# A change to a kernel

A Trainium2 kernel in raw Bass. Each change is traced through the code before it is run; then its result is given, and at the end why.

## The inputs

From the reference program:

~~~python
D_MODEL = 1024
BATCH = 1
SEQ = 256
DEPTH = 1
HEAD_DIM = 64
N_BRANCH = 4
BRANCH_WIDTH = D_MODEL // 2
SWA_HEADS = BRANCH_WIDTH // HEAD_DIM
SWA_KV_HEADS = SWA_HEADS // 4
SWA_WINDOW = 128
SWA_BLOCK = 128
CONV_CH = BRANCH_WIDTH
CONV_WIDTH = 31
FOX_HEADS = BRANCH_WIDTH // HEAD_DIM
FOX_QBLOCK = 128
FOX_FGATE_BIAS = 3.0
MOBA_HEADS = BRANCH_WIDTH // HEAD_DIM
MOBA_BLOCK = 256
MOBA_TOPK = 3
MOBA_QCHUNK = 128
D_FF = 2816
FFN_CONV_WIDTH = 3
REL_BUCKETS = 32
REL_MAX_DIST = 128
N_BIAS_HEADS = SWA_HEADS + MOBA_HEADS
EPS = 1e-6
NEG = -1e30
IN_SIZES = (
    SWA_HEADS * HEAD_DIM, SWA_KV_HEADS * HEAD_DIM, SWA_KV_HEADS * HEAD_DIM,
    2 * CONV_CH,
    FOX_HEADS * HEAD_DIM, FOX_HEADS * HEAD_DIM, FOX_HEADS * HEAD_DIM, FOX_HEADS,
    MOBA_HEADS * HEAD_DIM, MOBA_HEADS * HEAD_DIM, MOBA_HEADS * HEAD_DIM,
    N_BRANCH * D_MODEL,
)
D_IN = sum(IN_SIZES)
IN_SPLITS = tuple(int(s) for s in np.cumsum(IN_SIZES)[:-1])
CHUNK = 64
Q_BLOCK = 128
X_HEADS = 4
def setup_inputs(seed=0):
    out = dict(first_inputs(seed))
    for name, value in second_inputs(seed + 1).items():
        if name != "x":
            out[name + "_2"] = value
    return out
def setup_inputs(seed=0):
    import zlib
    import numpy as np
    out = dict(_drawn_inputs(seed))
    spreads = {}
    factors = {'sinks': 3.907,
     'lambda_k2_2': 3.256,
     'xattn_norm_g_2': 5.12,
     'mem_norm_g_2': 5.295,
     'b_gu_2': 47.185,
     'b_down_2': 54.216,
     'final_norm_g_2': 7.928,
     'ffn_norm_g_2': 6.332,
     'b_router_2': 8.0}
    for name, (base, spread) in spreads.items():
        noise = np.random.default_rng([zlib.crc32(name.encode()), seed]).standard_normal(out[name].shape)
        drawn = base * np.exp(spread * noise) if base else spread * noise
        out[name] = __import__('jax').numpy.asarray(drawn.astype(out[name].dtype))
    for name, factor in factors.items():
        out[name] = (out[name] * factor).astype(out[name].dtype)
    return out
~~~

## The kernel

This version passes the check below. Parts that the changes do not touch are left out, as marked.

~~~python
import math
from contextlib import ExitStack
import concourse.bass as bass
import numpy as np
from concourse import mybir
F32 = mybir.dt.float32
F32R = mybir.dt.float32r
I32 = mybir.dt.int32
ALU = mybir.AluOpType
ACT = mybir.ActivationFunctionType
AX = mybir.AxisListType
P = 128
S = 256
TT = S // P
D = 1024
KT = D // P
BR = D // 2
BT = BR // P
# ... lines 19 to 27 left out
EPS1, EPS2 = 1e-6, 1e-5
# ... lines 29 to 47 left out
SLOT = 2048
RING = 4
HIGHS = 3
# ... lines 51 to 63 left out
    half = ROT // 2
# ... lines 65 to 112 left out
class Done:
    def __init__(self, handle, by=1):
        self.handle, self.by, self.count, self.at = handle, by, 0, {}
    def step(self, *name):
        self.count += self.by
        if name:
            self.at[name] = self.count
        return self.handle, self.by
    def mark(self, *name):
        self.at[name] = self.count
    def last(self):
# ... lines 124 to 129 left out
    def wait_ge(self, done, value):
        if self.passed.get(done, 0) < value:
            self.passed[done] = value
            self.engine.wait_ge(done.handle, value)
class Banks:
# ... lines 135 to 138 left out
        self.idle, self.until = list(range(8)), [[] for _ in range(8)]
    def take(self, q, name, place=0):
        b = self.idle.pop(place)
        for done, step in self.until[b]:
            q.wait_ge(*done[step])
        self.of[name] = b
    def give(self, name, *until):
        b = self.of[name]
        self.until[b] = until
        self.idle.append(b)
class Split:
    def __init__(self, hi, lo):
        self.hi, self.lo = hi, lo
# ... lines 152 to 155 left out
def hybrid_moe_program(nc, a, out, const_cols):
    ctx = ExitStack()
    with ctx:
        def sem(name):
            return ctx.enter_context(nc.semaphore(name))
        pe, act, dve, pool = (Done(sem(n)) for n in ("pe_done", "act_done", "dve_done", "pool_done"))
# ... lines 162 to 173 left out
        def at(name, col, n, parts=P, dt=F32):
# ... lines 175 to 178 left out
        CONST, COLS = 0, -(-n_const // 8) * 8 + 64
        X = COLS + 4 * P
        H = X + KT * S
        HH = H + KT * S
        RSTD = HH + KT * S
# ... lines 184 to 189 left out
        const_sb = at("const_sb", CONST, n_const)
        cols_sb = at("cols_sb", COLS, 4 * P)
# ... lines 192 to 194 left out
        hs = Split(tiles(rounded("h_hi", HH, KT * S), KT), tiles(rounded("h_lo", H, KT * S), KT))
        rstd, mean_sb = at("rstd", RSTD, S), at("mean", RSTD + S, S)
# ... lines 197 to 200 left out
        banks = Banks()
        def bank(name):
            return bank_t[banks.of.get(name, 0)]
        sm_at = [SML]
        def small(name, n, parts=P, dt=F32):
            col = sm_at[0]
# ... lines 207 to 212 left out
        ident, ones = C("ident"), C("ones")
        rows = [
# ... lines 215 to 224 left out
        col_at, n_rows = {}, []
# ... lines 226 to 232 left out
        def col(name, i=0):
            return cols_sb[:, col_at[name] + i:col_at[name] + i + 1]
# ... lines 235 to 247 left out
        gain12, gain_sq = small("gain12", KT), small("gain_sq", KT)
# ... lines 249 to 256 left out
        YT = AR + 2560
        yt = tiles(at("yt", YT, 16 * S), 16)
# ... lines 259 to 268 left out
        def split_area(name, n, view):
            c = free[0]
            full = area(name, n)
# ... lines 272 to 278 left out
        KINDS = ("swa", "moba", "fox")
# ... lines 280 to 317 left out
        MIX = free[0]
        mix = tiles(area("mix", KT * S), KT)
        mix_s = Split(tiles(rounded("mix_hi", HH, KT * S), KT), tiles(rounded("mix_lo", MIX, KT * S), KT))
# ... lines 321 to 373 left out
        units, split_at = {}, {}
        def unit(name, transfers, split=True):
# ... lines 376 to 397 left out
        def memory_unit(i):
            columns(("ckv", i), w_ckv, i * 256)
        MIX_ORDER = (1, 0, 3, 2)
        for n in MIX_ORDER:
            for half in range(2):
                w_br, cs = a["w_br"][0, n], slice(half * 512, (half + 1) * 512)
# ... lines 404 to 447 left out
        high_r = [rounded(f"high{i}", HIGH0 + i * SLOT, SLOT) for i in range(HIGHS)]
        slot_of = {}
        def full_of(name):
            return slot_f[slot_of.get(name, "ring0")]
        def parts_of(name):
            return Split(high_r[split_at[name] % HIGHS], slot_r[slot_of.get(name, "ring0")])
        def landed(name):
            return slot_in[slot_of.get(name, "ring0")][("unit", name)]
# ... lines 456 to 466 left out
        YT_AT = {"swa": 0, "conv": 4, "fox": 8, "moba": 12}
# ... lines 468 to 489 left out
        def tensor_program(e):
            q = Waits(e)
            def matmul(o, lhs, rhs, start, stop):
                return e.matmul(o, lhs, rhs, start=start, stop=stop, skip_group_check=True)
# ... lines 494 to 497 left out
            def turn(name, src, ready, by):
                for i in range(4):
# ... lines 500 to 502 left out
                    for j in range(2):
                        for t in range(TT):
                            last = e.transpose(b[:, j * S + t * P:j * S + (t + 1) * P],
# ... lines 506 to 552 left out
            def memory_unit(i, between=None):
                if i < 4:
                    project(("ckv", i), ms, lambda k: pool["mem split", k], (act, ("ckv", i)), between=between)
                else:
                    project_tokens(("ckv", i), ms, lambda k: pool["mem split", k], (act, ("ckv", i)), between=between)
            q.wait_ge(*first_in["first"])
            turn("x", xin, lambda i: x_ins[i]["x"], lambda i: act if i % 2 else dve)
            def turn_rows(name, groups):
                banks.take(q, name)
                for t in groups:
                    r = n_rows[t]
                    q.wait_ge(*rows_ins[t]["rows"])
                    m = e.transpose(bank(name)[:, t * P:t * P + r], rows_sb[0:r, t * P:(t + 1) * P], ident[0:r, 0:r])
                m.then_inc(*pe.step(name))
                banks.give(name, (dve, name))
            turn_rows("cols", (0,))
            banks.take(q, "token norms")
            q.wait_ge(*dve["token norms"])
# ... lines 571 to 580 stand in the diff
                b = bank(name)
                w = Split(*(tiles(t, KT) for t in (parts_of(name).hi, parts_of(name).lo)))
                for k in range(KT):
                    q.wait_ge(*dve["lo", name, 2 * k // KT])
                    thrice(b[:, 0:S], w[:, k, 0:P], hs[:, k, :], k == 0, k == KT - 1)
                for t in range(TT):
                    for k in range(KT):
                        m = thrice(b[:, S + t * P:S + (t + 1) * P], hs[:, k, t * P:(t + 1) * P], w[:, k, P:2 * P], k == 0,
                                   k == KT - 1)
                m.then_inc(*pe.step(*name))
                banks.give(name, (dve, "ka"), (act, "va"))
            def forget_gate():
                banks.take(q, "forget")
                q.wait_ge(*dve["wfc split"])
# ... lines 595 to 603 left out
            q.wait_ge(*rest_in["rest"])
# ... lines 605 to 612 left out
            q.wait_ge(*dve["forget rows"])
# ... lines 614 to 622 left out
            def scores(n):
                for kind in KINDS:
                    banks.take(q, ("scores", kind, n))
                q.wait_ge(*act["qa", 1])
                q.wait_ge(*dve["ka"])
                q.wait_ge(*act["qd", 1])
                q.wait_ge(*dve["kd", 1])
                q.wait_ge(*act["qc", 1])
                q.wait_ge(*dve["kc", 1])
                for kind, i in ((SWA, 0), (MOBA, 0), (FOX, 0), (MOBA, 1), (SWA, 1), (FOX, 1)):
                    pair, r = n // 2, half_of(kind, n)
                    qt, kt = {SWA: (qa[r, pair, :], ka[r, :]), MOBA: (qd[r, pair, :], kd[r, pair, :]),
                              FOX: (qc[r, pair, :], kc[r, pair, :])}[kind]
                    b, c = bank(("scores", kind, n)), PARTS[i]
                    qs, ks = ((slice(128, 256), slice(0, 256)), (slice(0, 128), slice(0, 128)))[i]
                    m = matmul(b[:, c], qt[:, qs], kt[:, ks], True, True)
                    if i:
                        m.then_inc(*pe.step("scores", kind, n))
                        banks.give(("scores", kind, n), (dve, ("biased", kind, n)))
# ... lines 642 to 649 left out
            def values(n):
# ... lines 651 to 657 left out
                for kind, kb in ((SWA, 0), (MOBA, 0), (FOX, 0), (MOBA, 1), (SWA, 1), (FOX, 1)):
# ... lines 659 to 663 left out
                    if kb:
                        matmul(o[:, 128:256], v, prob[kind][:, 256:384], False, True).then_inc(*pe.step("values", kind, n))
                    else:
                        matmul(o, v, prob[kind][:, 0:256], True, False)
                for kind in KINDS:
                    if n % 2:
                        banks.give(("heads", kind, pair), (dve, ("heads", kind, pair)))
            def conv_norm(s):
                if s in (16, 17):
                    name = ("conv mean", "conv variance")[s - 16]
                    banks.take(q, name)
                    src = (conv, conv_sq)[s - 16]
                    q.wait_ge(*(dve["conv taps"], act["conv squares"])[s - 16])
                    for c in range(BT):
                        m = matmul(bank(name)[:, 0:S], ones, src[:, c, :], c == 0, c == BT - 1)
# ... lines 679 to 685 stand in the diff
                    turn_probs(("probs", kind, n), score[kind], dve["normed", kind, n])
                last = n == 7
# ... lines 688 to 693 stand in the diff
            def memory_step(i):
                if i == 0:
                    turn("mem", memx, lambda i: mem_in["mem"], lambda i: act if i % 2 else dve)
                if i == 1:
                    for j in range(4):
                        sums("mem_g", memn, j)
            step = 0
            for n in MIX_ORDER:
                for half in range(2):
                    name = ("br", n, half)
                    w = Split(*(tiles(t, BT) for t in (parts_of(name).hi, parts_of(name).lo)))
                    for jj in range(2):
                        mixed = ("mix", n, half, jj)
                        banks.take(q, mixed)
                        for j in range(2):
                            for k in range(BT):
                                q.wait_ge(*pool["branch split", n, k // 2])
# ... lines 711 to 765 left out
            for i in range(2):
                project(("upool", i), hs, h_of("attn_g"), (act, ("upool", i)))
                if i == 0:
                    banks.take(q, ("final_g", "sums"))
                    q.wait_ge(*pool["squares", "final_g"])
                    matmul(bank(("final_g", "sums"))[:, 0:S], ones, x_sq[:, 0, :], True, True).then_inc(*pe.step("sums", "final_g"))
                    banks.give(("final_g", "sums"), (act, ("root", "final_g")))
            for head in range(DIFF_H):
# ... lines 774 to 777 left out
                for c, qs, ks in ((PARTS[0], slice(128, 256), slice(0, 256)), (PARTS[1], slice(0, 128), slice(0, 128))):
                    for m in range(2):
                        name, r = ("dscores", head, m), slice(m * HD, (m + 1) * HD)
                        last = matmul(bank(name)[:, c], uq[r, head, qs], uk[r, head, ks], True, True)
                        if c is PARTS[1]:
                            last.then_inc(*pe.step(*name))
                            banks.give(name, (act, ("dexp", head, m)))
            for i in range(2):
                project_tokens(("uv", i), hs, h_of("attn_g"), (act, ("uv", i)))
            for head in range(DIFF_H):
                turn_probs(("dprobs", head), dscore[head], dve["difference", head])
            wp = full_of("wpool")[:, 0:BT * P].rearrange("p (g n) -> p g n", g=BT)
            q.wait_ge(*landed("wpool"))
            for g in range(BT):
# ... lines 792 to 798 stand in the diff
                banks.take(q, name)
                q.wait_ge(*act["uv", head // 2])
                q.wait_ge(*act["dprobs", head])
                v = [uv[:, kb, head * P:(head + 1) * P] for kb in range(2)]
                matmul(bank(name)[:, 0:S], v[0], dprob[head][:, 0:256], True, False)
                matmul(bank(name)[:, 128:256], v[1], dprob[head][:, 256:384], False, True).then_inc(*pe.step(*name))
                banks.give(name, (dve, name))
            def head_sums():
                for head in range(DIFF_H):
                    name = ("dsquares", head)
                    banks.take(q, name)
                    q.wait_ge(*act["dsquares", head])
                    matmul(bank(name)[:, 0:S], ones, rot_tmp[head], True, True).then_inc(*pe.step(*name))
                    banks.give(name, (act, ("droot", head)))
# ... lines 813 to 819 left out
            for i in (0, 1):
                half_unit(("out2", i), mix_s, mix_ready, 1).then_inc(*pe.step("out2", i))
# ... lines 822 to 1090 left out
        def sync_program(e):
            q = Waits(e)
            e.dma_start(const_sb[:, 0:2 * P], a["consts"][:, 0:2 * P]).then_inc(*first_in.step("first"))
            for i in range(4):
                cs = slice(i * 256, (i + 1) * 256)
                e.dma_start(xin[:, :, cs], a["x"][0][:, cs].rearrange("(t p) d -> p t d", p=P)).then_inc(*x_ins[i].step("x"))
            idle = [(f"ring{i}", None) for i in range(RING)]
# ... lines 1098 to 1148 left out
            for r in range(4):
                t, cs = r // 2, slice(r % 2 * 512, (r % 2 + 1) * 512)
# ... lines 1151 to 1153 left out
        def gpsimd_program(e):
# ... lines 1155 to 1201 left out
            def split_branch(n):
                for half in range(2):
                    cs = slice(BT * n + 2 * half, BT * n + 2 * half + 2)
# ... lines 1205 to 1218 left out
            for i, n in enumerate(MIX_ORDER):
                if i < 3:
                    split_branch(MIX_ORDER[i + 1])
                for half in range(2):
                    for jj in range(2):
                        d0 = half * 4 + 2 * jj
# ... lines 1225 to 1278 left out
            q.wait_ge(*pe["pools", BT - 1])
            for i in range(2):
                for c in range(2):
                    for part in range(2):
                        r0 = (2 * c + part) * NE
                        e.dma_start(bias_in[i][r0:r0 + NE, :], a["b_gu_2"][0][:, i * D + c * 512:i * D + (c + 1) * 512]).then_inc(
# ... lines 1285 to 1287 left out
            q.wait_ge(*pool["squares", "ffn_g"])
            for c in range(2):
                rs = slice((2 * c + 1) * NE, (2 * c + 2) * NE)
                for i in range(2):
                    cs = slice(i * 512, (i + 1) * 512)
# ... lines 1293 to 1295 left out
                    e.tensor_tensor(bias_r[rs, cs], bias_in[i][rs, :], bias_r[rs, cs], ALU.subtract).then_inc(*pool.step("bias lo", c))
# ... lines 1297 to 1300 left out
            for n in range(NE):
# ... lines 1302 to 1305 left out
                if n == NE // 2:
                    e.dma_start(fg_row, a["final_norm_g_2"].rearrange("(o n) -> o n", o=1).broadcast_to([P, D])).then_inc(
                        *fg_in.step("fg"))
        def scalar_program(e):
            q = Waits(e)
# ... lines 1311 to 1326 stand in the diff
                q.wait_ge(*pe[step])
                if scale is None:
                    af(dst, src, ACT.Copy).then_inc(*act.step(*name))
                else:
                    af(dst, src, ACT.Copy, scale=scale).then_inc(*act.step(*name))
            def two_of(name):
                return tiles(bank(name)[:, :], 2)
            def squares(norm, dst, src, i, ready):
                q.wait_ge(*ready)
                af(dst[:, 2 * i:2 * i + 2, :], src[:, 2 * i:2 * i + 2, :], ACT.Square, scale=D ** -0.5).then_inc(
                    *act.step("square", norm, i))
            def root(norm, eps, over):
# ... lines 1339 to 1342 left out
                af(rstd, bank((norm, "sums"))[:, 0:S], ACT.Sqrt, bias=eps_col[eps]).then_inc(*act.step("root", norm))
            def round_h(norm, blocks=range(KT)):
                for k in blocks:
                    q.wait_ge(*dve["h", norm, k])
                    af(hs.hi[:, k, :], h[:, k, :], ACT.Copy).then_inc(*act.step("h hi", norm, k))
            def memory_unit(i):
                name = ("ckv", i)
                ahead(name)
                if i < 4:
                    evac(name, ck[:, 2 * i:2 * i + 2, :], two_of(name), name)
                else:
                    evac(name, cv[:, :, (i - 4) * 256:(i - 3) * 256], two_of(name), name)
            def load_rows(t):
                r = 0
                for _, src, n in rows[t]:
                    flat = src if len(src.shape) == 1 else src.rearrange("a b -> (a b)")
                    e.dma_start(rows_sb[r:r + n, t * P:(t + 1) * P], flat.rearrange("(r p) -> r p", p=P)).then_inc(
                        *rows_ins[t].step("rows"))
# ... lines 1361 to 1363 left out
            sqrt_table()
            load_rows(3)
            load_rows(2)
            q.wait_ge(*dve["token squares"])
            q.wait_ge(*dve["eps"])
# ... lines 1369 to 1378 stand in the diff
                name = ("ub", c)
                ahead(name)
                q.wait_ge(*pe[name])
                if c >= 2:
                    q.wait_ge(*dve["glu", c - 2])
                af(th_conv[c % 2], two_of(name)[:, 1, :], ACT.Tanh, scale=0.5).then_inc(*act.step("conv tanh", c))
            for i in range(2):
                ahead(("qa", i))
                evac(("qa", i), qa[:, 2 * i:2 * i + 2, :], two_of(("qa", i)), ("qa", i), HD ** -0.5)
            q.wait_ge(*dve["forget abs"])
            af(ez, ez, ACT.Exp, scale=-1.0).then_inc(*act.step())
            q.wait_ge(*act.last())
            af(ez, ez, ACT.Ln, bias=1.0).then_inc(*act.step("forget log"))
            ahead(("ka", 0))
# ... lines 1393 to 1410 left out
            def gates(i):
# ... lines 1412 to 1415 left out
                for j in range(2):
                    af(gate[:, 2 * i + j, :], two_of(name)[:, j, :], ACT.Tanh, bias=half_b[:, 2 * i + j:2 * i + j + 1],
                       scale=0.5).then_inc(*act.step("gz", i))
# ... lines 1419 to 1429 left out
            def round_branch(n):
                for half in range(2):
                    cs = slice(BT * n + 2 * half, BT * n + 2 * half + 2)
# ... lines 1433 to 1451 left out
            def memory_step(i):
                if i == 0:
                    for j in (1, 3):
                        evac(("mem", j), memt[:, 2 * j:2 * j + 2, :], two_of(("mem", j)), ("mem", j))
                elif i == 1:
                    for j in range(4):
                        squares("mem_g", memn, memt, j, (act if j % 2 else dve)["mem", j])
                else:
                    if i == 2:
                        root("mem_g", EPS2, "ln1_g")
                        q.wait_ge(*pe["mem", 3])
                    for k in MEM_STEPS[i - 2]:
                        q.wait_ge(*dve["h", "mem_g", k])
                        af(ms.hi[:, k, :], memn[:, k, :], ACT.Copy).then_inc(*act.step("mem hi", k))
            step = 0
            for i, n in enumerate(MIX_ORDER):
# ... lines 1468 to 1470 left out
                for half in range(2):
                    ahead(("br", n, half))
                    if i == 3:
                        for jj in range(2):
                            p = 2 * half + jj
                            q.wait_ge(*dve["merged", n, half, jj])
                            af(merged_s.hi[:, 2 * p:2 * p + 2, :], merged[:, 2 * p:2 * p + 2, :], ACT.Copy).then_inc(
                                *act.step("merged hi", p))
                    if step:
                        memory_step(step - 1)
                    step += 1
            act.mark("branches end")
            memory_unit(0)
            def expert_biases():
                af(owners, C("owners").rearrange("p (c n) -> p c n", c=2), ACT.Copy).then_inc(*act.step("owners"))
                q.wait_ge(*bias_landed["bias"])
                for i in range(2):
                    af(bias_r[:, i * 512:(i + 1) * 512], bias_in[i], ACT.Copy).then_inc(*act.step("bias hi", i))
            def add_residual(w, norm):
                after_all(q, NORM_START[norm])
# ... lines 1491 to 1500 stand in the diff
            root("ln2_g", EPS1, "mem_g")
            round_h("ln2_g")
            memory_unit(1)
            after_all(q, "ff start")
            def ff_tanh(i):
# ... lines 1506 to 1508 left out
                af(th_ff[i % 2], uf[i % 3][:, 0, :], ACT.Tanh, scale=0.5).then_inc(*act.step("ff tanh", i))
            for i in range(FT):
                name = ("up", i)
                ahead(name, 2 if i else 1)
                q.wait_ge(*pe[name])
                q.wait_ge(*dve["cols"])
                if i >= 3:
                    q.wait_ge(*dve["ff", i - 3])
                for j in range(2):
                    f = j * FT + i
                    af(uf[i % 3][:, j, :], two_of(name)[:, j, :], ACT.Identity, bias=col("ffn_b", f), scale=col("tap2", f)).then_inc(
# ... lines 1520 to 1523 left out
            for i in range(FT // 2):
                ahead(("down", i))
                if i == 3:
# ... lines 1527 to 1530 left out
                    af(cosine, posf, ACT.Sin, scale=0.5).then_inc(*act.step("half sine"))
            sqrt_table()
            q.wait_ge(*dve["gain squares"])
            af(gain_sq, gain_sq, ACT.Sqrt).then_inc(*act.step("gain root"))
            q.wait_ge(*act["gain root"])
            act.mark("block2")
            after_all(q, "block2")
            for i in range(4):
                q.wait_ge(*dve["residual", "down", i])
                for k in (2 * i, 2 * i + 1):
                    af(h[:, k, :], x[:, k, :], ACT.Square, scale=gain_sq[:, k:k + 1]).then_inc(*act.step("square", "attn_g", i))
# ... lines 1542 to 1553 left out
            for i in range(2):
                ahead(("upool", i))
                evac(("upool", i), up[:, 2 * i:2 * i + 2, :], two_of(("upool", i)), ("upool", i))
                if i == 0:
                    root("final_g", EPS1, "attn_g")
# ... lines 1559 to 1564 left out
                    for i, c in enumerate(PARTS):
                        af(dmap(head, m)[:, c], b[:, c], ACT.Exp, bias=st[:, i:i + 1], accum_out=st[:, 2 + i:3 + i]).then_inc(
                            *act.step("dexp", head, m))
            for i in range(2):
                ahead(("uv", i))
# ... lines 1570 to 1585 stand in the diff
            evac(("ckv", 5), cv[:, :, 256:512], two_of(("ckv", 5)), ("ckv", 5))
            for head in range(DIFF_H):
                q.wait_ge(*dve["dheads normed", head])
                af(mix_s.hi[:, BT + head, :], mix[:, BT + head, :], ACT.Copy).then_inc(*act.step("mix hi", BT + head))
            act.mark("xattn start")
            add_residual("out2", "xattn_g")
            root("xattn_g", EPS2, "final_g")
            round_h("xattn_g")
            memory_unit(6)
            act.mark("cross start")
            after_all(q, "cross start")
            for i in range(4):
                ahead(("cq", i))
                evac(("cq", i), cq[:, 2 * i:2 * i + 2, :], two_of(("cq", i)), ("cq", i), 256 ** -0.5)
# ... lines 1600 to 1611 left out
            def round_co(head):
                q.wait_ge(*dve["cheads", head])
                af(mix_s.hi[:, 2 * head:2 * head + 2, :], co[:, 2 * head:2 * head + 2, :], ACT.Copy).then_inc(*act.step("co hi", head))
# ... lines 1615 to 1693 left out
        def vector_program(e):
            q = Waits(e)
            split_done = [0]
            def tt(o, i, j, op):
                return e.tensor_tensor(o, i, j, op)
            def ts(o, i, s1, op1, s2=None, op2=None):
                if op2 is None:
                    return e.tensor_scalar(o, i, s1, None, op1)
                return e.tensor_scalar(o, i, s1, s2, op1, op2)
            def stt(o, i, s, j, op1, op2):
                return e.scalar_tensor_tensor(out=o, in0=i, scalar=s, in1=j, op0=op1, op1=op2)
            def own():
                q.wait_ge(*dve.last())
            def rest(u, half):
                hi, full, lo = high_r[split_at[u] % HIGHS], full_of(u), parts_of(u).lo
                cs = slice(half * 1024, (half + 1) * 1024)
                q.wait_ge(*act["hi", u, half])
                tt(lo[:, cs], full[:, cs], hi[:, cs], ALU.subtract).then_inc(*dve.step("lo", u, half))
            def ahead(name, more=2):
                for u in split_order[split_done[0]:split_at[name] + more + 1]:
                    split_done[0] += 1
                    for half in range(2):
                        rest(u, half)
            def two_of(name):
                return tiles(bank(name)[:, :], 2)
            def evac(name, dst, src, step):
                q.wait_ge(*pe[step])
                e.tensor_copy(dst, src).then_inc(*dve.step(*name))
            def squares(norm, dst, src, i, ready):
# ... lines 1723 to 1725 left out
            def apply(norm, src, dst, lo=None, steps=None, gain=None):
                for k in range(KT + 2) if steps is None else steps:
                    if k == 0:
                        q.wait_ge(*act["root", norm])
                        e.reciprocal(rstd, rstd).then_inc(*dve.step("rstd", norm))
                        own()
                    if k < KT:
                        stt(dst[:, k, :], src[:, k, :], col(norm, k) if gain is None else gain[:, k:k + 1], rstd, ALU.mult, ALU.mult).then_inc(*dve.step("h", norm, k))
                    if lo is not None and k >= 2:
                        q.wait_ge(*act["h hi", norm, k - 2])
                        tt(lo[:, k - 2, :], dst[:, k - 2, :], hs.hi[:, k - 2, :], ALU.subtract).then_inc(
                            *dve.step("h split", norm, k - 2))
            def memory_unit(i):
                ahead(("ckv", i))
            e.memset(relb, 1.0).then_inc(*dve.step("relb ones"))
            for eps in eps_col:
                e.memset(eps_col[eps], eps).then_inc(*dve.step("eps"))
            for i in range(4):
# ... lines 1744 to 1748 left out
                if i == 2:
                    evac(("x", 0), x[:, 0:2, :], two_of(("x", 0)), ("x", 0))
            own()
            e.tensor_reduce(token_norm, token_sums, AX.X, ALU.add).then_inc(*dve.step("token squares"))
            evac(("x", 2), x[:, 4:6, :], two_of(("x", 2)), ("x", 2))
            q.wait_ge(*act["token roots"])
            e.reciprocal(token_norm, token_norm).then_inc(*dve.step())
            own()
            for t in range(TT):
                ts(mean_sb[:, t * P:(t + 1) * P], ident, token_norm[:, t:t + 1], ALU.mult).then_inc(*dve.step("token norms"))
            def columns_of(name, groups):
                q.wait_ge(*pe[name])
                for t in groups:
# ... lines 1762 to 1787 stand in the diff
            e.memset(glu[:, :, 0:PAD], 0.0).then_inc(*dve.step())
            for c in range(BT):
                name = ("ub", c)
                ahead(name)
# ... lines 1792 to 1797 stand in the diff
                for j in range(2 * s, min(2 * s + 2, CONV_W)):
                    for c in range(BT):
                        w = cols_sb[:, cw0 + j * BT + c:cw0 + j * BT + c + 1]
                        if j == 0:
                            own()
                            ts(conv[:, c, :], glu[:, c, 0:S], w, ALU.mult, col("conv_b", c), ALU.add).then_inc(*dve.step("tap", 0, c))
                        else:
                            q.wait_ge(*dve["tap", j - 1, c])
                            stt(conv[:, c, :], glu[:, c, j:j + S], w, conv[:, c, :], ALU.mult, ALU.add).then_inc(*dve.step("tap", j, c))
            def conv_step(s):
# ... lines 1808 to 1811 left out
                elif s == 16:
                    q.wait_ge(*pe["conv mean"])
                    ts(mean_sb, bank("conv mean")[:, 0:S], 1.0 / BR, ALU.mult).then_inc(*dve.step("conv mean"))
                    own()
                    tt(conv, conv, mean_sb.rearrange("p (o s) -> p o s", o=1).broadcast_to([P, BT, S]), ALU.subtract).then_inc(
# ... lines 1817 to 1820 left out
                elif s in (19, 20, 21, 22):
                    c = s - 19
                    if c == 0:
                        own()
                        tt(conv, conv, mean_sb.rearrange("p (o s) -> p o s", o=1).broadcast_to([P, BT, S]), ALU.mult).then_inc(
                            *dve.step())
                        own()
                    ts(conv[:, c, :], conv[:, c, :], col("conv_ln_g", c), ALU.mult, col("conv_ln_b", c), ALU.add).then_inc(
                        *dve.step("conv scaled", c))
                    q.wait_ge(*act["conv silu", c])
                    ts(conv[:, c, :], conv[:, c, :], 0.5, ALU.mult).then_inc(*dve.step())
# ... lines 1832 to 1864 left out
            def maxima(kind, n):
# ... lines 1866 to 1872 left out
                q.wait_ge(*pe["scores", kind, n])
                if n:
                    q.wait_ge(*pe["probs", kind, n - 1])
                for c, cs, t in zip(PARTS, (slice(0, 256), slice(128, 256)), (1, 0)):
# ... lines 1877 to 1879 left out
                    else:
                        tt(sc[:, c], b[:, c], toep[i % 8][:, cs], ALU.add).then_inc(*dve.step("biased", kind, n))
# ... lines 1882 to 1884 left out
                if kind == "swa":
                    own()
                    ts(nm, nm, neg_sinks[:, head_of(kind, n):head_of(kind, n) + 1], ALU.min).then_inc(*dve.step("maxima", kind, n))
            def normalise(kind, n):
                st, sc = stat_of(kind, n), score[kind]
                sm = st[:, 2:4]
                if kind == "swa":
                    q.wait_ge(*act["sink exp", n])
                    tt(sm, sm, st[:, 4:6], ALU.add).then_inc(*dve.step())
                    own()
                q.wait_ge(*act["exp", kind, n])
                e.reciprocal(sm, sm).then_inc(*dve.step())
# ... lines 1897 to 1902 stand in the diff
                normalise(KINDS[0], n)
# ... lines 1904 to 1918 stand in the diff
            dve.mark("attention end")
            after_all(q, "attention end")
            def memory_step(i):
                if i == 0:
                    for j in (0, 2):
                        evac(("mem", j), memt[:, 2 * j:2 * j + 2, :], two_of(("mem", j)), ("mem", j))
                elif i >= 2:
                    ks = MEM_STEPS[i - 2]
                    apply("mem_g", memt, memn, steps=ks)
            step = 0
# ... lines 1929 to 1934 stand in the diff
                        q.wait_ge(*pe[mixed])
                        if i == 0:
                            stt(merged[:, d0:d0 + 2, :], g, 1.0, two_of(mixed), ALU.add, ALU.mult).then_inc(*dve.step(*mixed))
                            continue
                        p = PROD[n, half, jj]
                        if i == 2 or (i == 3):
                            q.wait_ge(*(pool if i == 2 else pool)["merged", MIX_ORDER[i - 1], half, jj])
                        stt(tiles(prod[p], 2), g, 1.0, two_of(mixed), ALU.add, ALU.mult).then_inc(*dve.step(*mixed))
                        if i == 3:
# ... lines 1944 to 1953 stand in the diff
            memory_unit(0)
            def add_residual(w, norm, scale=None):
# ... lines 1956 to 1962 stand in the diff
                        own()
                    q.wait_ge(*pe[w, i])
                    if scale is None:
                        tt(xs, two_of((w, i)), xs, ALU.add).then_inc(*dve.step("residual", w, i))
                    else:
# ... lines 1968 to 1973 stand in the diff
            apply("ln2_g", x, h, hs.lo)
            memory_unit(1)
            after_all(q, "ff start")
            def ff_product(i):
                t = uf[i % 3]
                q.wait_ge(*act["ff tanh", i])
                stt(th_ff[i % 2], th_ff[i % 2], 1.0, t[:, 0, :], ALU.add, ALU.mult).then_inc(*dve.step())
                own()
                tt(ff[:, i, :], th_ff[i % 2], t[:, 1, :], ALU.mult).then_inc(*dve.step("ff", i))
            for i in range(FT):
                name, t = ("up", i), uf[i % 3]
                ahead(name)
                q.wait_ge(*act["ff first", i])
                for lag, tap in ((1, "tap1"), (2, "tap0")):
                    if lag == 2:
                        own()
                    for j in range(2):
                        f = j * FT + i
                        stt(t[:, j, lag:S], two_of(name)[:, j, 0:S - lag], col(tap, f), t[:, j, lag:S], ALU.mult, ALU.add).then_inc(
# ... lines 1993 to 1996 left out
            for i in range(FT // 2):
                ahead(("down", i))
                if i == 1:
                    q.wait_ge(*lams_in["lams"])
                    for n in range(2):
                        own()
                        tt(lprod, lams[:, 2 * n * HD:(2 * n + 1) * HD], lams[:, (2 * n + 1) * HD:(2 * n + 2) * HD], ALU.mult).then_inc(
# ... lines 2004 to 2073 left out
            def difference(head):
# ... lines 2075 to 2081 left out
                ts(s1, s1, lamv[:, 2:3], ALU.mult).then_inc(*dve.step())
                own()
                for i, c in enumerate(PARTS):
                    ts(e1[:, c], e1[:, c], s1[:, i:i + 1], ALU.mult).then_inc(*dve.step())
                for i, c in enumerate(PARTS):
                    if i == 0:
                        own()
                    stt(e0[:, c], e0[:, c], s0[:, i:i + 1], e1[:, c], ALU.mult, ALU.subtract).then_inc(*dve.step("difference", head))
            dmaxima(0)
            for head in range(DIFF_H):
                if head + 1 < DIFF_H:
                    dmaxima(head + 1)
# ... lines 2094 to 2108 stand in the diff
                tt(mix_s.lo[:, k, :], mix[:, k, :], mix_s.hi[:, k, :], ALU.subtract).then_inc(*dve.step("mix split", k))
            for head in range(DIFF_H):
                q.wait_ge(*act["droot", head])
                e.reciprocal(rot_tmp[head], rot_tmp[head]).then_inc(*dve.step())
                own()
                stt(mix[:, BT + head, :], mix[:, BT + head, :], col("subln"), rot_tmp[head], ALU.mult, ALU.mult).then_inc(
# ... lines 2115 to 2120 left out
            apply("xattn_g", x, h, hs.lo)
# ... lines 2122 to 2126 left out
            def cross_softmax(head):
# ... lines 2128 to 2134 left out
                for t in range(TT):
                    ts(ex[:, t * S:(t + 1) * S], ex[:, t * S:(t + 1) * S], st[:, 2 + t:3 + t], ALU.mult).then_inc(
                        *dve.step("cnormed", head))
            def split_co(head):
# ... lines 2139 to 2141 left out
                tt(mix_s.lo[:, 2 * head:2 * head + 2, :], co[:, 2 * head:2 * head + 2, :], mix_s.hi[:, 2 * head:2 * head + 2, :],
                   ALU.subtract).then_inc(*dve.step("co split", head))
# ... lines 2144 to 2326 left out
            last = x_tok[:, 1, 512:D]
# ... lines 2328 to 2338 left out
            for r in range(4):
                t, cs = r // 2, slice(r % 2 * 512, (r % 2 + 1) * 512)
# ... lines 2341 to 2352 left out
        def _(e):
            sync_program(e)
        @block.gpsimd
        def _(e):
            gpsimd_program(e)
        @block.scalar
        def _(e):
            scalar_program(e)
        @block.tensor
        def _(e):
            tensor_program(e)
        @block.vector
        def _(e):
# ... lines 2366 to 2386 left out
~~~

## The check

Each version is built for the chip and then run in the instruction-level simulator with its race detector on. The run must end, and the outputs must be finite and agree with the reference within bounds. A version can fail by a data race, a semaphore race, a deadlock, NaN or inf, wrong values, a read of memory that it has not written, or a refusal by the build. The simulator fills memory that was never written with NaN and refuses most reads of bytes that still belong to an earlier tile. The race detector takes semaphore waits and drains, with what follows from them, as order. Queue order serves between TensorE's matmuls and transposes, except in the row-tile case below; on another engine it does not order a compute instruction's write after an earlier compute instruction's read, whatever the distance. It also counts as data races, when nothing orders them, two engines on one PSUM bank and 32-partition quadrant, reads included; two matmuls from different row tiles of one tiling mode into one bank and quadrant; and two Pool instructions in which different Q7 cores both read or both write the same 16 partitions, the cores being counted from each operand's start partition. A wait on an engine's compute instruction covers its earlier compute instructions. Most reads of SBUF or PSUM bytes last written under another tensor's name are refused, padding included.

## Change 1, to the kernel above

~~~diff
--- before.py
+++ after.py
@@ -571,10 +571,17 @@
             for t in range(TT):
                 m = matmul(bank("token norms")[:, t * P:(t + 1) * P], ones, mean_sb[:, t * P:(t + 1) * P], True, True)
             m.then_inc(*pe.step("token norms"))
-            banks.give("token norms", (dve, "token rows"))
+            banks.give("token norms", (act, "token rows"))
+            banks.take(q, "idle products")
+            for _ in range(2):
+                m = matmul(bank("idle products")[:, 0:S], ones, const_sb[:, 0:S], True, True)
+            m.then_inc(*pe.step("idle products"))
+            banks.give("idle products", (pe, "idle products"))
             for c in range(BT):
                 project(("ub", c), hs, h_of("ln1_g"), (dve, ("glu", c)),
-                        between=None if c else lambda: turn_rows("more cols", (1, 2, 3)))
+                        between=None if c else lambda: turn_rows("more cols", (2, 3)))
+                if c == 1:
+                    turn_rows("last cols", (1,))
             def ka_and_va():
                 name = ("ka", 0)
                 banks.take(q, name)
@@ -679,7 +686,8 @@
                     m.then_inc(*pe.step(name))
                     banks.give(name, ((dve, "conv mean"), (act, "conv root"))[s - 16])
             for n in range(8):
-                scores(n)
+                if n == 0:
+                    scores(n)
                 project(("gz", 2 * n), hs, h_of("ln1_g"), (act, ("gz", 2 * n)))
                 conv_norm(13 + 3 * n)
                 for kind in KINDS:
@@ -688,6 +696,7 @@
                 project(("gz", 2 * n + 1), hs, h_of("ln1_g"), (act, ("gz", 2 * n + 1)), between=(lambda: values(n)) if last else None)
                 conv_norm(14 + 3 * n)
                 if not last:
+                    scores(n + 1)
                     values(n)
                 conv_norm(15 + 3 * n)
             pe.mark("attention end")
@@ -792,7 +801,7 @@
                 banks.take(q, ("pools", g))
                 q.wait_ge(*pool["pooled", g])
                 matmul(bank(("pools", g))[:, 0:S], wp[:, g, :], pooled[:, g, :], True, True).then_inc(*pe.step("pools", g))
-                banks.give(("pools", g), (dve, ("pools", g)))
+                banks.give(("pools", g), (dve, ("mix split", g)))
             pe.mark("wpool")
             for head in range(DIFF_H):
                 name = ("dheads", head)
@@ -1311,16 +1320,17 @@
             split_done = [0]
             def af(o, i, f, **k):
                 return e.activation(o, i, f, **k)
+            def high(u, half):
+                hi, full, cs = high_r[split_at[u] % HIGHS], full_of(u), slice(half * 1024, (half + 1) * 1024)
+                af(hi[:, cs], full[:, cs], ACT.Copy).then_inc(*act.step("hi", u, half))
             def ahead(name, more=2):
                 for u in split_order[split_done[0]:split_at[name] + more + 1]:
                     split_done[0] += 1
-                    hi, full = high_r[split_at[u] % HIGHS], full_of(u)
                     q.wait_ge(*landed(u))
                     if split_at[u] >= HIGHS:
                         q.wait_ge(*pe[split_order[split_at[u] - HIGHS]])
                     for half in range(2):
-                        cs = slice(half * 1024, (half + 1) * 1024)
-                        af(hi[:, cs], full[:, cs], ACT.Copy).then_inc(*act.step("hi", u, half))
+                        high(u, half)
             def sqrt_table():
                 af(spare[0:1, 0:1], ones[0:1, 0:1], ACT.Sqrt).then_inc(*act.step())
             def evac(name, dst, src, step, scale=None):
@@ -1369,10 +1379,14 @@
             af(token_norm, token_norm, ACT.Sqrt, bias=eps_col[EPS1]).then_inc(*act.step("token roots"))
             for i in (1, 3):
                 evac(("x", i), x[:, 2 * i:2 * i + 2, :], two_of(("x", i)), ("x", i))
+            split_done[0] = 1
+            q.wait_ge(*landed(("ub", 0)))
+            high(("ub", 0), 0)
+            evac(("token rows",), rstd, bank("token norms")[:, 0:S], ("token norms",))
+            round_h("ln1_g", range(0, KT // 2))
+            high(("ub", 0), 1)
+            round_h("ln1_g", range(KT // 2, KT))
             load_rows(1)
-            round_h("ln1_g", range(0, KT // 2))
-            ahead(("ub", 0), 0)
-            round_h("ln1_g", range(KT // 2, KT))
             q.wait_ge(*wfc_in["wfc"])
             af(wfc_s.hi, wfc, ACT.Copy).then_inc(*act.step("wfc hi"))
             for c in range(BT):
@@ -1491,10 +1505,13 @@
                 for i in range(4):
                     if i == 1 and norm == "ffn_g":
                         expert_biases()
-                    ahead((w, i))
+                    if i == 2:
+                        sqrt_table()
+                    if i < 3:
+                        ahead((w, i))
                     if i % 2:
                         squares(norm, h, x, i, dve["residual", w, i])
-                sqrt_table()
+                ahead((w, 3))
             act.mark("ln2 start")
             add_residual("out", "ln2_g")
             act.mark("ff start")
@@ -1570,16 +1587,15 @@
                 evac(("uv", i), uv[:, :, i * 256:(i + 1) * 256], two_of(("uv", i)), ("uv", i))
             for head in range(DIFF_H):
                 evac(("dprobs", head), dprob[head], bank(("dprobs", head))[:, 0:384], ("dprobs", head))
+            q.wait_ge(*pe["pools", BT - 1])
+            for g in range(BT):
+                af(mix_s.hi[:, g, :], bank(("pools", g))[:, 0:S], ACT.Copy, scale=col("pool_scale", g)).then_inc(
+                    *act.step("mix hi", g))
             ahead(("ckv", 5))
             sqrt_table()
             for head in range(DIFF_H):
                 q.wait_ge(*dve["dheads", head])
                 af(rot_tmp[head], mix[:, BT + head, :], ACT.Square, scale=DIFF_V ** -0.5).then_inc(*act.step("dsquares", head))
-            for g in range(BT):
-                q.wait_ge(*dve["pools", g])
-                if g == 0:
-                    q.wait_ge(*pe["pools", 3])
-                af(mix_s.hi[:, g, :], mix[:, g, :], ACT.Copy).then_inc(*act.step("mix hi", g))
             for head in range(DIFF_H):
                 q.wait_ge(*pe["dsquares", head])
                 af(rot_tmp[head], bank(("dsquares", head))[:, 0:S], ACT.Sqrt, bias=eps_col[EPS2]).then_inc(*act.step("droot", head))
@@ -1762,26 +1778,25 @@
                     r = n_rows[t]
                     e.tensor_copy(cols_sb[:, t * P:t * P + r], bank(name)[:, t * P:t * P + r]).then_inc(*dve.step(name))
             columns_of("cols", (0,))
-            evac(("token rows",), rstd, bank("token norms")[:, 0:S], ("token norms",))
-            own()
             split_done[0] = 1
-            for half in range(2):
-                for k in range(4 * half, 4 * half + 4):
-                    q.wait_ge(*(act if k // 2 % 2 else dve)["x", k // 2])
-                    stt(h[:, k, :], x[:, k, :], col("ln1_g", k), rstd, ALU.mult, ALU.mult).then_inc(*dve.step("h", "ln1_g", k))
-                for k in range(4 * half, 4 * half + 4):
-                    q.wait_ge(*act["h hi", "ln1_g", k])
-                    tt(hs.lo[:, k, :], h[:, k, :], hs.hi[:, k, :], ALU.subtract).then_inc(*dve.step("h split", "ln1_g", k))
-                rest(("ub", 0), half)
-            columns_of("more cols", (1, 2, 3))
+            rest(("ub", 0), 0)
+            q.wait_ge(*act["token rows"])
+            q.wait_ge(*dve["cols"])
+            def low_first(k):
+                q.wait_ge(*act["h hi", "ln1_g", k])
+                tt(hs.lo[:, k, :], h[:, k, :], hs.hi[:, k, :], ALU.subtract).then_inc(*dve.step("h split", "ln1_g", k))
+            for k in range(KT):
+                q.wait_ge(*(act if k // 2 % 2 else dve)["x", k // 2])
+                stt(h[:, k, :], x[:, k, :], col("ln1_g", k), rstd, ALU.mult, ALU.mult).then_inc(*dve.step("h", "ln1_g", k))
+                if k:
+                    low_first(k - 1)
+                if k == KT // 2:
+                    rest(("ub", 0), 1)
+            low_first(KT - 1)
+            columns_of("more cols", (2, 3))
             own()
             ts(col("subln"), col("subln"), 1.0 - LAM_INIT, ALU.mult).then_inc(*dve.step())
             ts(cols_sb[:, cw0:cw0 + CONV_W * BT], cols_sb[:, cw0:cw0 + CONV_W * BT], 0.5, ALU.mult).then_inc(*dve.step("cols scaled"))
-            g1, g2 = (cols_sb[:, col_at[n]:col_at[n] + KT] for n in ("final_g", "attn_g"))
-            tt(gain12, g1, g2, ALU.mult).then_inc(*dve.step())
-            tt(gain_sq, g1, g1, ALU.mult).then_inc(*dve.step())
-            own()
-            ts(gain_sq, gain_sq, EPS2, ALU.add, 1.0 / D, ALU.mult).then_inc(*dve.step("gain squares"))
             q.wait_ge(*sinks_in["sinks"])
             ts(neg_sinks, sinks, -1.0, ALU.mult).then_inc(*dve.step())
             ts(half_b, cols_sb[:, col_at["b_gate"]:col_at["b_gate"] + 32], 0.5, ALU.mult).then_inc(*dve.step("half bias"))
@@ -1792,6 +1807,13 @@
                 q.wait_ge(*act["conv tanh", c])
                 stt(glu[:, c, PAD:PAD + S], th_conv[c % 2], 1.0, two_of(name)[:, 0, :], ALU.add, ALU.mult).then_inc(
                     *dve.step("glu", c))
+            columns_of("last cols", (1,))
+            own()
+            g1, g2 = (cols_sb[:, col_at[n]:col_at[n] + KT] for n in ("final_g", "attn_g"))
+            tt(gain12, g1, g2, ALU.mult).then_inc(*dve.step())
+            tt(gain_sq, g1, g1, ALU.mult).then_inc(*dve.step())
+            own()
+            ts(gain_sq, gain_sq, EPS2, ALU.add, 1.0 / D, ALU.mult).then_inc(*dve.step("gain squares"))
             q.wait_ge(*act["wfc hi"])
             tt(wfc_s.lo, wfc, wfc_s.hi, ALU.subtract).then_inc(*dve.step("wfc split"))
             def taps(s):
@@ -1897,6 +1919,11 @@
                 own()
                 for i, c in enumerate(PARTS):
                     ts(sc[:, c], sc[:, c], sm[:, i:i + 1], ALU.mult).then_inc(*dve.step("normed", kind, n))
+            def heads(n):
+                for kind in KINDS:
+                    q.wait_ge(*pe["values", kind, n])
+                    e.tensor_copy(yt[:, YT_AT[kind] + n // 2, :], bank(("heads", kind, n // 2))[:, 0:S]).then_inc(
+                        *dve.step("heads", kind, n // 2))
             for n in range(8):
                 maxima(KINDS[0], n)
                 maxima(KINDS[1], n)
@@ -1904,15 +1931,14 @@
                 maxima(KINDS[2], n)
                 normalise(KINDS[1], n)
                 normalise(KINDS[2], n)
+                if n % 2 == 0 and n:
+                    heads(n - 1)
                 ahead(("gz", 2 * n))
                 conv_step(13 + 3 * n)
                 ahead(("gz", 2 * n + 1))
                 conv_step(14 + 3 * n)
-                if n % 2:
-                    for kind in KINDS:
-                        q.wait_ge(*pe["values", kind, n])
-                        e.tensor_copy(yt[:, YT_AT[kind] + n // 2, :], bank(("heads", kind, n // 2))[:, 0:S]).then_inc(
-                            *dve.step("heads", kind, n // 2))
+                if n == 7:
+                    heads(n)
                 conv_step(15 + 3 * n)
             for n in range(4):
                 dve.mark("branch", n)
@@ -1929,6 +1955,8 @@
             for i, n in enumerate(MIX_ORDER):
                 for half in range(2):
                     ahead(("br", n, half))
+                    if step >= 3:
+                        memory_step(step - 1)
                     for jj in range(2):
                         mixed, d0 = ("mix", n, half, jj), half * 4 + 2 * jj
                         g = gate[:, n * KT + d0:n * KT + d0 + 2, :]
@@ -1944,10 +1972,13 @@
                             own()
                             tt(merged[:, d0:d0 + 2, :], merged[:, d0:d0 + 2, :], tiles(prod[p], 2), ALU.add).then_inc(
                                 *dve.step("merged", n, half, jj))
+                    if i == 3:
+                        for jj in range(2):
+                            d0 = half * 4 + 2 * jj
                             q.wait_ge(*act["merged hi", d0 // 2])
                             tt(merged_s.lo[:, d0:d0 + 2, :], merged[:, d0:d0 + 2, :], merged_s.hi[:, d0:d0 + 2, :],
                                ALU.subtract).then_inc(*dve.step("merged split", d0 // 2))
-                    if step:
+                    if step in (1, 2):
                         memory_step(step - 1)
                     step += 1
             dve.mark("branches end")
@@ -1956,7 +1987,8 @@
                 after_all(q, NORM_START[norm])
                 for i in range(4):
                     xs = x[:, 2 * i:2 * i + 2, :]
-                    ahead((w, i))
+                    if i < 2:
+                        ahead((w, i))
                     if norm == "xattn_g":
                         q.wait_ge(*act["square", "final_g", 3])
                         apply("final_g", x, x, steps=(2 * i, 2 * i + 1))
@@ -1968,6 +2000,8 @@
                         stt(xs, two_of((w, i)), scale, xs, ALU.mult, ALU.add).then_inc(*dve.step("residual", w, i))
                     if i % 2 == 0:
                         squares(norm, h, x, i, dve["residual", w, i])
+                    if i >= 2:
+                        ahead((w, i))
             dve.mark("ln2 start")
             add_residual("out", "ln2_g", 0.5)
             dve.mark("ff start")
@@ -2094,15 +2128,14 @@
                 difference(head)
             for i in range(2):
                 ahead(("uv", i))
-            memory_unit(5)
             for g in range(BT):
                 q.wait_ge(*pe["pools", g])
-                ts(mix[:, g, :], bank(("pools", g))[:, 0:S], col("pool_scale", g), ALU.mult).then_inc(*dve.step("pools", g))
+                q.wait_ge(*act["mix hi", g])
+                stt(mix_s.lo[:, g, :], bank(("pools", g))[:, 0:S], col("pool_scale", g), mix_s.hi[:, g, :], ALU.mult,
+                    ALU.subtract).then_inc(*dve.step("mix split", g))
             for head in range(DIFF_H):
                 evac(("dheads", head), mix[:, BT + head, :], bank(("dheads", head))[:, 0:S], ("dheads", head))
-            for g in range(BT):
-                q.wait_ge(*act["mix hi", g])
-                tt(mix_s.lo[:, g, :], mix[:, g, :], mix_s.hi[:, g, :], ALU.subtract).then_inc(*dve.step("mix split", g))
+            memory_unit(5)
             def low_head(head):
                 k = BT + head
                 q.wait_ge(*act["mix hi", k])
~~~

### Trace

1. The hunks in order, without judgement.
- PE start: the "token norms" bank is released by ACT; a new bank "idle products"; `rows` group 1 moves to a new bank "last cols".
- PE attention: `scores(n + 1)` moves ahead of `values(n)`.
- PE pools: the bank is released by `(dve, ("mix split", g))`.
- ACT start: `high` is factored out; ACT writes `rstd`; `load_rows(1)` comes later.
- ACT residual: `sqrt_table` and the last `ahead` move.
- ACT pools: `mix_s.hi` is made from PSUM with a column scale.
- DVE start: interleaved `stt`/`low_first`; gain products after "last cols".
- DVE attention: `heads(n)` is deferred.
- DVE branches: `memory_step` is earlier from step 3 on; the merged split follows both jj.
- DVE residual: `ahead` comes later for i >= 2.
- DVE pools: `mix_s.lo` is made directly; `memory_unit(5)` comes later.

2. Idle products. The operands are `ones` and `const_sb[:, 0:S]`, with S = 256 = 2*P. The sync queue loads columns 0:2*P under `first_in`, and PE waited for `first_in["first"]`. Both matmuls have start True, write one bank, and nobody reads it; TensorE order covers the rewrite. The next taker waits `pe["idle products"]`, which is already issued. Closed.

3. Start handshake. ACT: hi(ub0,0), "token rows", round 0..3, hi(ub0,1), round 4..7. DVE: `rest(("ub", 0), 0)`, wait "token rows", then h0; h1, low0; ... h4, low3, `rest(..., 1)`; h5, low4; ... h7, low6; low7. Could `rest(..., 1)` block? It needs ACT past round 3, which needs h3, issued before. Round 4 needs h4, also before it. Low7 needs round 7, which needs h7. "token rows" needs PE "token norms", which needs DVE "token norms", earlier on DVE. No cycle.
`rstd` is written by ACT and read by DVE after `q.wait_ge(*act["token rows"])`; `dve["cols"]` covers `col("ln1_g")`. `hs.lo` lies on H, as h does; the write to block k follows `act["h hi", "ln1_g", k]`, which is ACT's read of h[k] and itself waited on DVE's write. Closed.

4. Does `high` now run before its area is free? It follows `landed(("ub", 0))` and the evacuation of x 3, so PE's transposes of x are over, and ACT has already waited for the token squares. The area's neighbours are left out, but the printed readers of other buffers between the old and new place, such as "token norms", the column turns and the rounding of h, have operands that stay live in the passing code beside other unit buffers.

5. Columns. "last cols" is turned after ub1 and copied after glu 3. DVE needs ub2 and ub3 first: only two more bank takes, against seven other banks in a FIFO of eight, so PE does not wait on "last cols" before ub3. `load_rows(1)` is issued before ACT's conv loop and waits for nothing on PE. Between the two copies DVE reads subln, conv weights and b_gate; the products of final_g and attn_g wait for the second copy with `own()`. The list assigning rows to groups is left out, so membership of group 1 is not visible; the move of exactly the two gains is consistent with them being there. ACT reads the gain squares behind `dve["gain squares"]`.

6. Attention banks. Can `pop` find no bank? At odd n, heads hold 3, so 5 are idle; `scores(n + 1)` takes 3. Enough. At n = 2: after `values(1)` the idle list is two others, scores(2)'s three, heads' three. gz4, three probs and gz5 take five, so `scores(3)` takes the three heads banks and waits for `dve["heads", kind, 0]`. DVE issues `heads(1)` in trip 2 after normalise(2), needing `pe["values", kind, 1]`, already behind PE. No cycle. At n = 1 conv mean and conv variance add two takes, which only wait on consumers of earlier PE work.
First trip: scores(0), probs(0), scores(1), values(0). Last: scores(7) in trip 6; values(7) lies inside gz15, whose low part DVE splits in `ahead(("gz", 13))`, in trip 6, before `heads(7)`. Heads run for 1, 3, 5 (trips 2, 4, 6) and 7: all four pairs.
`maxima(kind, n)` still waits for `probs, n - 1` before overwriting score, and the scores banks' takers wait for "biased". Closed.

7. Branches. At step 3 DVE does memory_step(2) before its products, and k == 0 waits `act["root", "mem_g"]`. ACT's root stands in its step 3 and needs the PE sums, fed by squares of ACT's step 2, fed by DVE's evacuations at step 1's end. None needs DVE's step 3 products. PE's call site of `memory_step` is left out. At step 6 ACT waits for merged before its memory step, while DVE does its memory step first; for later k `apply` without lo waits for nothing from ACT. The merged split of both jj follows both products, and ACT's merged hi needs only those. Closed on the printed lines.

8. Residual. With `more=2`, ahead(w,1) covers w3, so DVE holds the low parts of w2 and w3 before its late `ahead`. ACT's hi of w3 needs `pe[w0]` (HIGHS = 3). DVE at i = 2 then splits w3+1, which ACT made in its i = 2 trip after squares 1, needing residual 1 only. ACT's squares 3 needs residual 3, which DVE issues before `ahead((w, 3))`. No cycle. The earlier sqrt table is followed by Square and Copy, and a load is put before any activation that needs one, as the Trainium skill's ScalarE page says.

9. Pools. ACT waits `pe["pools", BT - 1]`, reads bank g, steps "mix hi" g; DVE waits that step and reads bank g. While DVE reads g, ACT can only be on a later bank, so no two engines meet on one; the Trainium skill's PSUM page counts read against read as a collision. The bank is freed by DVE's later read, which covers ACT's.
`mix_s.hi` lies on HH like `hs.hi`: uv projections, its last printed PE readers, precede pools on PE, so the wait covers them. `mix_s.lo` lies on MIX, where DVE previously wrote `mix[:, g, :]` at the same place; now the bytes are written under the lo name and read by PE under it. No printed line still reads `mix[:, g]` for g < 4 or `dve["pools", g]`.

10. Are the operands legal? DVE `scalar_tensor_tensor` has one PSUM tensor, one SBUF tensor and a [P,1] scalar: allowed. ACT Copy now has `scale=col("pool_scale", g)`, a pointer. The Trainium skill gives scale as an immediate or a [128,1] pointer, but also says Copy gets its own operand handling without detail. The kernel uses pointer scales only with Square and Identity in print. No stated rule refuses it, so this remains the build risk. The value is right: hi = round(x*s), lo = x*s - hi.

11. `memory_unit(5)` after dheads: DVE's evacuation needs PE dheads, whose loop stands right after pools and needs only uv and dprobs. ACT's `ahead(("ckv", 5))` follows mix hi and precedes its wait for dheads. No cycle.

12. Weighing: no certain fault was found. The remaining risks are the pointer scale on Copy, then the unseen row groups, then PE's unseen memory-step site. The riskiest new access is the shared read of the pools bank, closed by `q.wait_ge(*act["mix hi", g])`. The forecast is that the version passes.

Verdict before the run: it passes the check (chance of passing: 80 in 100).

### Result

The version passed the check. It also gave the right result on a Trainium2 chip.

## Why change 1 passed

A near version failed with a data race:

~~~text
RaceCondition: Single-core race (core 0)
READ(cols_sb_50) without proper synchronization with prior op WRITE(cols_sb_50) which is DVE instruction #19, but this READ is only synchronized with DVE instructions through #18.
Prior Instruction I-15206 : DVE TensorCopy wait:S[pe_done]>=5 out=[dt.float32@cols_sb_50_set:[[512, 128], [1, 112]]] in=[dt.float32@bank4_set:[[512, 128], [1, 112]]]  update:S[dve_done]++1
[cut]
~~~

From that version to this one:

~~~diff
--- before.py
+++ after.py
@@ -1782,4 +1782,5 @@
             rest(("ub", 0), 0)
             q.wait_ge(*act["token rows"])
+            q.wait_ge(*dve["cols"])
             def low_first(k):
                 q.wait_ge(*act["h hi", "ln1_g", k])
~~~

The place most easily broken is DVE's read-after-write on `cols_sb`. `columns_of("cols", (0,))` copies the columns, and the first `stt(h[:, k, :], ...)` reads `col("ln1_g", k)`. In the kernel before the change, DVE's own evacuation of `rstd` and an `own()` stood between them, and that wait covered the earlier copy too.

Change 1 moves the evacuation to ACT and drops the `own()`. Waiting on `act["token rows"]` does not replace it: ACT's chain leads through PE's "token norms" back to `dve["token norms"]`, which is stepped before the column copy. `q.wait_ge(*dve["cols"])` restores the order.

The near version lacks only this line. Its message names the write, a DVE TensorCopy to `cols_sb_50` that is DVE instruction #19, and says the read is synchronized only through #18. The message as printed does not name the reader; the first `stt` is the likely one.

The deciding rule comes from the check as stated, which takes waits and drains as order, and from the message. The Trainium skill's VectorE page supports it: the DRAIN does not make a same-engine read-after-write safe. It lists a semaphore among the measured remedies, and one intervening DVE op as another. The near version on a chip is not run.

The trace in hindsight. The forecast was right. Step 3 decided it: it named `dve["cols"]` as covering `col("ln1_g")`, the line whose absence failed the near version. Step 5 rested on the left-out row grouping, step 7 on PE's left-out call of `memory_step`, step 4 on unseen neighbouring buffers, and step 10 left open whether Copy takes a pointer scale. The pass, with a right result on the chip, settles these: the build accepts `ACT.Copy` with `scale=col("pool_scale", g)`, and the grouping and call order hold in this version. Step 12 called the shared read of the pools bank the riskiest new access; the near run shows that the column read needed its wait as well.

To carry over. When an evacuation and its `own()` move from DVE to another engine, list every earlier DVE write that this wait also covered, and check that each later DVE reader still has a wait on that write, since the other engine's step may reach back only to an older DVE step.
